# Norm sums moved to split float32r matmuls over aliased buffers, and the fourth query head moved to another PSUM bank with new waits and a new DVE order

A Trainium2 kernel in raw Bass, reviewed for correctness before it was run.

## The reference

~~~python
import math
import jax, jax.numpy as jnp
from jax import lax
import numpy as np
D_MODEL = 1024
BATCH = 1
SEQ = 512
DEPTH = 2
N_MIXERS = 2
N_HEADS = 16
A_LATENT = 128
A_VHEAD = 64
IDX_HEADS = 8
IDX_DIM = 64
TOPK_MAX = 256
Q_BLOCK = 128
B_KV_HEADS = 2
B_HEAD_DIM = 64
WINDOW = 128
D_FF = ((8 * D_MODEL + 3 * 256 - 1) // (3 * 256)) * 256
REL_BUCKETS = 32
REL_MAX_DIST = 128
EPS = 1e-6
A_SIZES = [N_HEADS * A_LATENT, A_LATENT, IDX_HEADS * IDX_DIM, IDX_DIM, IDX_HEADS]
A_IN = sum(A_SIZES)
B_SIZES = [N_HEADS * B_HEAD_DIM, B_KV_HEADS * B_HEAD_DIM, B_KV_HEADS * B_HEAD_DIM]
B_IN = sum(B_SIZES)
N_A_LAYERS = (DEPTH + 1) // 2
N_B_LAYERS = DEPTH // 2
kernel_name = "hybrid_dsa_swa_sink_t5bias_swiglu"
def _split(proj, sizes):
    offs, o = [], 0
    for s in sizes[:-1]:
        o += s
        offs.append(o)
    return jnp.split(proj, offs, axis=-1)
def rms_norm(x, g):
    xf = x.astype(jnp.float32)
    y = xf * lax.rsqrt(jnp.mean(xf * xf, axis=-1, keepdims=True) + EPS)
    return (y * g.astype(jnp.float32)).astype(x.dtype)
def rel_bucket(rel):
    n = jnp.maximum(rel, 0)
    max_exact = REL_BUCKETS // 2
    nf = jnp.maximum(n, max_exact).astype(jnp.float32)
    large = max_exact + (jnp.log(nf / max_exact) / math.log(REL_MAX_DIST / max_exact)
                         * (REL_BUCKETS - max_exact)).astype(jnp.int32)
    large = jnp.minimum(large, REL_BUCKETS - 1)
    return jnp.where(n < max_exact, n, large)
def dsa_mixer(h, w_in, latent_g, w_uv, w_out, rel_bias):
    B, T, _ = h.shape
    H, R = N_HEADS, A_LATENT
    k_sel = min(TOPK_MAX, T // 4)
    nblk = T // Q_BLOCK
    q_lat, c_kv, q_idx, k_idx, w_idx = _split(h @ w_in, A_SIZES)
    q_lat = q_lat.reshape(B, T, H, R)
    q_idx = q_idx.reshape(B, T, IDX_HEADS, IDX_DIM)
    c_kv = rms_norm(c_kv, latent_g)
    w_idx = w_idx * (IDX_HEADS ** -0.5)
    def to_blocks(a):
        return jnp.moveaxis(a.reshape((B, nblk, Q_BLOCK) + a.shape[2:]), 1, 0)
    s_pos = jnp.arange(T)
    def block(args):
        i, qlb, qib, wib = args
        t_pos = i * Q_BLOCK + jnp.arange(Q_BLOCK)
        dots = jnp.einsum('bqjd,bsd->bqjs', qib, k_idx) * (IDX_DIM ** -0.5)
        score = jnp.einsum('bqj,bqjs->bqs', wib, jax.nn.relu(dots)).astype(jnp.float32)
        causal = s_pos[None, :] <= t_pos[:, None]
        score = jnp.where(causal[None], score, -jnp.inf)
        _, idx = lax.top_k(score, k_sel)
        valid = idx <= t_pos[None, :, None]
        kv = jax.vmap(lambda c, ix: c[ix])(c_kv, idx)
        logits = jnp.einsum('bqhr,bqkr->bhqk', qlb, kv).astype(jnp.float32) * (R ** -0.5)
        bias = rel_bias[rel_bucket(t_pos[None, :, None] - idx)]
        logits = logits + jnp.transpose(bias, (0, 3, 1, 2)).astype(jnp.float32)
        logits = jnp.where(valid[:, None], logits, -jnp.inf)
        p = jax.nn.softmax(logits, axis=-1).astype(kv.dtype)
        return jnp.einsum('bhqk,bqkr->bqhr', p, kv)
    o = lax.map(block, (jnp.arange(nblk), to_blocks(q_lat), to_blocks(q_idx), to_blocks(w_idx)))
    o = jnp.moveaxis(o, 0, 1).reshape(B, T, H, R)
    o = jnp.einsum('bthr,hrd->bthd', o, w_uv).reshape(B, T, H * A_VHEAD)
    return o @ w_out
def swa_mixer(h, w_in, b_in, sinks, w_out, b_out, rel_bias):
    B, T, _ = h.shape
    W, G, KV, Dh = WINDOW, N_HEADS // B_KV_HEADS, B_KV_HEADS, B_HEAD_DIM
    nb = T // W
    q, k, v = _split(h @ w_in + b_in, B_SIZES)
    q = q.reshape(B, nb, W, KV, G, Dh)
    k = k.reshape(B, nb, W, KV, Dh)
    v = v.reshape(B, nb, W, KV, Dh)
    def with_prev(a):
        prev = jnp.pad(a, ((0, 0), (1, 0), (0, 0), (0, 0), (0, 0)))[:, :-1]
        return jnp.concatenate([prev, a], axis=2)
    kk, vv = with_prev(k), with_prev(v)
    logits = jnp.einsum('bnqkgd,bnskd->bnkgqs', q, kk).astype(jnp.float32) * (Dh ** -0.5)
    rel = (W + jnp.arange(W))[:, None] - jnp.arange(2 * W)[None, :]
    in_win = (rel >= 0) & (rel < W)
    key_exists = (jnp.arange(nb)[:, None] * W + jnp.arange(2 * W)[None, :] - W) >= 0
    mask = in_win[None] & key_exists[:, None, :]
    bias = rel_bias[rel_bucket(rel)].reshape(W, 2 * W, KV, G)
    logits = logits + jnp.transpose(bias, (2, 3, 0, 1)).astype(jnp.float32)
    logits = jnp.where(mask[None, :, None, None], logits, -jnp.inf)
    sink = jnp.broadcast_to(sinks.reshape(KV, G)[None, None, :, :, None, None].astype(jnp.float32),
                            logits.shape[:-1] + (1,))
    p = jax.nn.softmax(jnp.concatenate([logits, sink], axis=-1), axis=-1)[..., :-1]
    o = jnp.einsum('bnkgqs,bnskd->bnqkgd', p.astype(vv.dtype), vv)
    return o.reshape(B, T, N_HEADS * Dh) @ w_out + b_out
def swiglu(h, w_gate_up, w_down):
    g, u = jnp.split(h @ w_gate_up, 2, axis=-1)
    return (jax.nn.silu(g) * u) @ w_down
def setup_inputs(seed: int = 0) -> dict:
    key = jax.random.key(seed)
    ks = jax.random.split(key, 20)
    f = jnp.float32
    def w(k, shape, fan_in):
        return jax.random.normal(k, shape, f) * (fan_in ** -0.5)
    def gain(k, shape):
        return 1.0 + 0.02 * jax.random.normal(k, shape, f)
    return {
        "x": jax.random.normal(ks[0], (BATCH, SEQ, D_MODEL), f),
        "rel_bias": 0.5 * jax.random.normal(ks[1], (REL_BUCKETS, N_HEADS), f),
        "attn_norm": gain(ks[2], (DEPTH, D_MODEL)),
        "ffn_norm": gain(ks[3], (DEPTH, D_MODEL)),
        "final_norm": gain(ks[4], (D_MODEL,)),
        "a_w_in": w(ks[5], (N_A_LAYERS, D_MODEL, A_IN), D_MODEL),
        "a_latent_norm": gain(ks[6], (N_A_LAYERS, A_LATENT)),
        "a_w_uv": w(ks[7], (N_A_LAYERS, N_HEADS, A_LATENT, A_VHEAD), A_LATENT),
        "a_w_out": w(ks[8], (N_A_LAYERS, N_HEADS * A_VHEAD, D_MODEL), N_HEADS * A_VHEAD),
        "b_w_in": w(ks[9], (N_B_LAYERS, D_MODEL, B_IN), D_MODEL),
        "b_b_in": 0.02 * jax.random.normal(ks[10], (N_B_LAYERS, B_IN), f),
        "b_sinks": 0.5 * jax.random.normal(ks[11], (N_B_LAYERS, N_HEADS), f),
        "b_w_out": w(ks[12], (N_B_LAYERS, N_HEADS * B_HEAD_DIM, D_MODEL), N_HEADS * B_HEAD_DIM),
        "b_b_out": 0.02 * jax.random.normal(ks[13], (N_B_LAYERS, D_MODEL), f),
        "ffn_w_gate_up": w(ks[14], (DEPTH, D_MODEL, 2 * D_FF), D_MODEL),
        "ffn_w_down": w(ks[15], (DEPTH, D_FF, D_MODEL), D_FF),
    }
def reference(x, rel_bias, attn_norm, ffn_norm, final_norm,
              a_w_in, a_latent_norm, a_w_uv, a_w_out,
              b_w_in, b_b_in, b_sinks, b_w_out, b_b_out,
              ffn_w_gate_up, ffn_w_down):
    for layer in range(DEPTH):
        j = layer // N_MIXERS
        h = rms_norm(x, attn_norm[layer])
        if layer % N_MIXERS == 0:
            x = x + dsa_mixer(h, a_w_in[j], a_latent_norm[j], a_w_uv[j], a_w_out[j], rel_bias)
        else:
            x = x + swa_mixer(h, b_w_in[j], b_b_in[j], b_sinks[j], b_w_out[j], b_b_out[j], rel_bias)
        h = rms_norm(x, ffn_norm[layer])
        x = x + swiglu(h, ffn_w_gate_up[layer], ffn_w_down[layer])
    return rms_norm(x, final_norm)
_drawn_inputs = setup_inputs
def setup_inputs(seed=0):
    import zlib
    import numpy as np
    out = dict(_drawn_inputs(seed))
    spreads = {}
    factors = {'ffn_norm': 2.842,
     'final_norm': 8.289,
     'a_latent_norm': 6.796,
     'b_b_in': 21.914,
     'b_sinks': 31.51,
     'b_b_out': 18.451}
    for name, (base, spread) in spreads.items():
        noise = np.random.default_rng([zlib.crc32(name.encode()), seed]).standard_normal(out[name].shape)
        drawn = base * np.exp(spread * noise) if base else spread * noise
        out[name] = __import__('jax').numpy.asarray(drawn.astype(out[name].dtype))
    for name, factor in factors.items():
        out[name] = (out[name] * factor).astype(out[name].dtype)
    return out
~~~

## The kernel before

This version passed the check below.

Parts that the change does not touch are left out, as marked.

~~~python
from contextlib import ExitStack
import numpy as np
import concourse.bass as bass
from concourse import mybir
F32 = mybir.dt.float32
F32R = mybir.dt.float32r
ALU = mybir.AluOpType
ACT = mybir.ActivationFunctionType
P = 128
D = 1024
T = 512
DM = D // P
NB = T // P
FF = 2816
FT = FF // P
H = 16
R = 128
DH = 64
JI = 8
TOPK = 128
BUCKETS, MAX_DIST = 32, 128
EPS = 1e-6
BIG = 1e30
TAKEN = -3e38
A_CKV, A_QI, A_KI = H * R, H * R + R, H * R + R + JI * DH
OFF = [0, P, 3 * P, 6 * P]
CAUSAL = 10 * P
WIN = 7 * P
SIDE = P // 4
OFFB = [0, P + SIDE, 3 * P + 2 * SIDE, 5 * P + 3 * SIDE]
ROW_B_ALL = 7 * P + 4 * SIDE
SINK_AT, SINK_STEP = P, 2 * P + SIDE
C_ID, C_DUP, C_CAUSAL, C_HOT = 0, P, 2 * P, 3 * P
ROW_A, ROW_B = 640, 384
GLEN = ROW_A + ROW_B
C_END = C_HOT + GLEN
# ... lines 37 to 40 left out
SLOT = 2048
AHEAD = 5
KD = FT // 2
CUT_WIDE, CUT_DOWN = (1024, 2048), (768, KD * P)
# ... lines 45 to 55 left out
SQ_BANK = (4, 5, 7)
V_BLOCK = (0, 1, 2, 3, 1, 0, 2, 3)
NORM_SQ = {1: (4, 5), 2: (2, 3), 3: (5, 7), 4: (2, 3)}
B_OUT_BANK = (4, 1, 2, 3, 0, 1, 2, 3)
# ... lines 60 to 76 left out
def trunk(nc, x_in, rel_bias, par_in, a_w_in, a_w_uv, a_w_out, b_w_in, b_sinks, b_w_out,
          w_gate_up, w_down, consts, bias_row, bias_toep, out):
    ctx = ExitStack()
    with ctx:
        def sb(name, shape, dt=F32, where=ctx):
            return where.enter_context(nc.sbuf_tensor(name, shape, dt))
        def sem(name):
            return ctx.enter_context(nc.semaphore(name))
# ... lines 85 to 97 left out
        y_t = sb("y_t", [P, 2, T], F32, ym)
        ym.close()
        pt_m = ExitStack()
        pt = sb("pt", [P, 3, CAUSAL], F32, pt_m)
        pt_m.close()
        xs_hi = sb("xs_hi", [P, DM * T], F32R)
        xs_lo = sb("xs_lo", [P, DM * T], F32R)
        raw = sb("raw", [P, 2, SLOT])
        v_m = ExitStack()
        a_v = sb("a_v", [P, 2, SLOT], F32, v_m)
        v_m.close()
        w_hi = sb("w_hi", [P, 2, SLOT], F32R)
        w_lo = sb("w_lo", [P, 2, SLOT], F32R)
        tab = sb("tab", [P, P])
        ones = sb("ones", [P, P])
        sqm = ExitStack()
        sq_mem = sb("sq_mem", [P, 2 * T], F32, sqm)
        sqm.close()
        toep_m = ExitStack()
        b_toep = sb("b_toep", [P, 2, 2, 2 * P], F32, toep_m)
        toep_m.close()
        mask = sb("mask", [P, CAUSAL - P], F32R)
        ident_r = sb("ident_r", [P, P], F32R)
        ss = sb("ss", [P, T])
        std = sb("std", [P, T])
        rstd = sb("rstd", [P, T])
        sq = sq_mem[:, 0:2 * T].rearrange("p (s n) -> p s n", s=2)
        early = ExitStack()
        x_tok = sb("x_tok", [P, NB, D], F32, early)
        hot = sb("hot", [BUCKETS + 1, GLEN], F32, early)
        g_sb = sb("g_sb", [H, GLEN], F32, early)
        rel_sb = sb("rel_sb", [BUCKETS + 1, H], F32, early)
        par_rows = sb("par_rows", [59, P], F32, early)
        early.close()
        am = ExitStack()
        q_hi = sb("q_hi", [P, H, T], F32R, am)
        q_lo = sb("q_lo", [P, H, T], F32R, am)
        toep = sb("toep", [P, 2, T], F32, am)
        work = sb("work", [P, CAUSAL], F32, am)
        cT_hi = sb("cT_hi", [P, T], F32R, am)
        cT_lo = sb("cT_lo", [P, T], F32R, am)
        rel_m = ExitStack()
        relu = sb("relu", [P, 4, T], F32, rel_m)
        rel_m.close()
        uv_hi = sb("uv_hi", [P, H, DH], F32R, am)
        uv_lo = sb("uv_lo", [P, H, DH], F32R, am)
# ... lines 144 to 146 left out
        top8 = sb("top8", [P, 3, 8], F32, am)
        w_col = sb("w_col", [P, 3, JI], F32, am)
        tab_a = sb("tab_a", [P, 2 * P], F32, am)
        low = sb("low", [P, 2, NB], F32, am)
# ... lines 151 to 194 left out
        ps = ctx.enter_context(nc.psum_tensor("ps", [P, 8, T], F32))
# ... lines 196 to 198 left out
        G_ATTN, G_FFN, G_FINAL, B_IN, B_OUT, G_LAT = (0, 8), (16, 24), 32, 40, 50, 58
        GAIN = [G_ATTN[0], G_FFN[0], G_ATTN[1], G_FFN[1]]
# ... lines 201 to 204 left out
        id_in, tab_in, small_in, sink_in = sem("id_in"), sem("tab_in"), sem("small_in"), sem("sink_in")
        x_in_s = [sem("x_in_fore"), sem("x_in_rear")]
        raw_fore = sem("raw_fore")
        hot_in = sem("hot_in")
        set_up = sem("set_up")
        x_tr = sem("x_tr")
        x_new = sem("x_new")
        sq_done = sem("sq_done")
        ss_done = sem("ss_done")
        xhi_done, xlo_done = sem("xhi_done"), sem("xlo_done")
        ss_zero = sem("ss_zero")
        ss_sum = sem("ss_sum")
        std_done, rstd_done = sem("std_done"), sem("rstd_done")
        par_t, par_done = sem("par_t"), sem("par_done")
        g_mm, g_done, row_out, toep_out = sem("g_mm"), sem("g_done"), sem("row_out"), sem("toep_out")
        kw_done, ki_dup, ki_h, ki_l, w_tr, w_done = (sem(n) for n in
                                                     ("kw_done", "ki_dup", "ki_h", "ki_l", "w_tr", "w_done"))
        qi_h, qi_l = sem("qi_h"), sem("qi_l")
        dots, relu_done, acc_done, acc_zero = sem("dots"), sem("relu_done"), sem("acc_done"), sem("acc_zero")
        craw_done, csq_done, css_sum, cstd_done, crstd_done, cn_done = (
            sem(n) for n in ("craw_done", "csq_done", "css_sum", "cstd_done", "crstd_done", "cn_done"))
        cT_h, cT_l = sem("cT_h"), sem("cT_l")
        id_done, rel_one = sem("id_done"), sem("rel_one")
        av_mm, av_done = sem("av_mm"), sem("av_done")
        qa_done = sem("qa_done")
        topk = sem("topk")
        mask_done = sem("mask_done")
# ... lines 232 to 257 left out
        TAB = 16
# ... lines 259 to 411 left out
        def _(pool):
# ... lines 413 to 417 left out
            def split_lo(n, it=0):
                for half in range(2):
                    split_lo_half(n, half, it)
            nc.gpsimd.memset(ones[:, :], 1.0).then_inc(set_up, 1)
            nc.gpsimd.memset(eps[:, :], EPS).then_inc(set_up, 1)
            nc.gpsimd.memset(ss[:, :], 0.0).then_inc(set_up, 1)
            nc.gpsimd.memset(raw[:, 1, :].rearrange("p (k n) -> p k n", k=DM)[:, :, P + DH + JI:2 * P], 0.0)\
                .then_inc(set_up, 1)
            nc.gpsimd.memset(work[:, :], 0.0).then_inc(set_up, 1)
            for n in range(S_A2 + 2):
                split_lo(n)
                if n == 0:
                    pool.wait_ge(tab_in, TAB)
                    pool.wait_ge(set_up, 5)
                    for i in range(1, NB):
                        d = OFF[i] - P + i * P
                        nc.gpsimd.tensor_tensor(work[:, d:d + P], work[:, d:d + P], causal, ALU.subtract)\
                            .then_inc(acc_zero, 1)
            def q_part(h):
# ... lines 437 to 439 left out
                nc.gpsimd.tensor_tensor(q_lo[:, h, :], q_new[h % 2], q_hi[:, h, :].bitcast(F32),
                                        ALU.subtract).then_inc(ql_done, 1)
            split_lo(S_A2 + 2)
            for h in range(3):
# ... lines 444 to 446 left out
            nc.gpsimd.tensor_tensor(uv_lo[:, :, :], uv_raw[:, :, :], uv_hi[:, :, :].bitcast(F32),
                                    ALU.subtract).then_inc(uvl_done, 1)
            split_lo(S_A2 + 4)
            for h in range(3, 7):
# ... lines 451 to 503 left out
        def _(pe):
            def mm3(dst, wh, wl, xh, xl, start, stop, **kw):
                nc.tensor.matmul(dst, wh, xh, start=start, stop=False, **kw)
                nc.tensor.matmul(dst, wh, xl, start=False, stop=False, **kw)
                return nc.tensor.matmul(dst, wl, xh, start=False, stop=stop, **kw)
            def mm3_two(dst, wh, wl, xh, xl):
                for w, x, first, end in ((wh, xh, True, False), (wh, xl, False, False), (wl, xh, False, True)):
                    for u in range(2):
                        last = nc.tensor.matmul(dst[u], w[u], x[u], start=first, stop=end)
                return last
            def tile(dst, n, it, col, ncol, rhs_hi, rhs_lo, k0=0, nk=DM, start=True, stop=True):
                second = 0 if S_BQ <= n < S_BO else (CUT_DOWN if nk == KD else CUT_WIDE)[0] // ncol
                for k in range(nk):
# ... lines 517 to 522 left out
            def first_tiles(dst, n, e, ks=range(DM)):
                for k in ks:
                    if k in (0, CUT_WIDE[0] // 256):
                        pe.wait_ge(lo_done, 2 * n + 1 + (k > 0))
                    pe.wait_ge(xlo_done, DM * e + k + 1)
                    for u in range(2):
                        c = k * 256 + u * P
                        last = mm3(dst[u], w_hi[:, n % 2, c:c + P], w_lo[:, n % 2, c:c + P],
                                   xh(k), xl(k), k == 0, k == DM - 1)
                        if k == DM - 1:
                            last.then_inc(unit_done, 1)
            def xh(k):
                return xs_hi[:, k * T:(k + 1) * T]
            def xl(k):
                return xs_lo[:, k * T:(k + 1) * T]
            def norm_sum(e):
                pe.wait_ge(ss_done, DM * (e + 1))
                nc.tensor.matmul(ps[:, 6, :], ones[:, :], ss[:, :], start=True, stop=True).then_inc(ss_sum, 1)
            def x_turn(half):
                pe.wait_ge(x_in_s[half], 16 * NB)
                for m in range(half * DM // 2, (half + 1) * DM // 2):
                    if m == 6:
                        pe.wait_ge(g_done, 2)
                    for t in range(NB):
                        last = nc.tensor.transpose(ps[:, m, t * P:(t + 1) * P],
                                                   x_tok[:, t, m * P:(m + 1) * P], ident)
                    last.then_inc(x_tr, 1)
            pe.wait_ge(id_in, 16)
            pe.wait_ge(small_in, 16)
            nc.tensor.transpose(ps[:, 7, 0:59], par_rows[:, :], ident[0:59, 0:59]).then_inc(par_t, 1)
            pe.wait_ge(hot_in, 32)
            pe.wait_ge(rel_one, 1)
            nc.tensor.matmul(ps[0:H, 6, :], rel_sb[:, :], hot[:, 0:T], start=True, stop=True).then_inc(g_mm, 1)
            pe.wait_ge(par_done, 1)
            nc.tensor.matmul(ps[0:H, 7, 0:GLEN - T], rel_sb[:, :], hot[:, T:GLEN], start=True, stop=True).then_inc(g_mm, 1)
            x_turn(0)
            x_turn(1)
            pe.wait_ge(x_new, 2)
            first_tiles((ps[:, 0, :], ps[:, 1, :]), 0, 0)
            pe.wait_ge(x_new, 4)
            tile(ps[:, 2, :], 1, 0, 0, 256, xh, xl)
            pe.wait_ge(set_up, 3)
            norm_sum(0)
            tile(ps[:, 3, :], 1, 0, P, 256, xh, xl)
            tile(ps[:, 5, :], 2, 0, 0, 256, xh, xl)
            pe.wait_ge(kw_done, 2)
            pe.wait_ge(tab_in, TAB)
            nc.tensor.matmul(ps[:, 4, :], dup, kw[0:DH, :], start=True, stop=True).then_inc(ki_dup, 1)
            for i in range(1, NB):
                last = nc.tensor.transpose(ps[:, 7, i * JI:(i + 1) * JI], kw[DH:DH + JI, i * P:(i + 1) * P],
                                           ident[DH:DH + JI, DH:DH + JI])
            last.then_inc(w_tr, 1)
            pe.wait_ge(craw_done, 1)
            tile(ps[:, 0, :], 2, 0, P, 256, xh, xl)
            pe.wait_ge(ki_l, 1)
            for i in range(1, NB):
                h = i - 1
                n = S_A2 + h // 2
                pe.wait_ge(qa_done, h + 1)
                pe.wait_ge(lo_done, 2 * n + 2)
                def dots_two(j):
                    d = h * JI + j
                    if d >= 4:
                        pe.wait_ge(relu_done, d - 2)
                    else:
                        pe.wait_ge(qi_l, d + 2)
# ... lines 589 to 594 left out
                def query(ks):
                    for k in ks:
                        c = k * 256 + (h % 2) * P
                        last = mm3(ps[:, 4 + h % 2, :], w_hi[:, n % 2, c:c + P], w_lo[:, n % 2, c:c + P],
                                   xh(k), xl(k), k == 0, k == DM - 1)
                    return last
                lead = 2 if i == 1 else 0
                if lead:
                    query(range(0, lead))
                dots_two(0)
                dots_two(2)
                query(range(lead, 4 + lead // 2))
                dots_two(4)
                dots_two(6)
                query(range(4 + lead // 2, DM)).then_inc(unit_done, 1)
            pe.wait_ge(csq_done, 1)
            nc.tensor.matmul(ps[:, 6, :], ones[:, :], sq[:, 0, :], start=True, stop=True).then_inc(css_sum, 1)
            pe.wait_ge(relu_done, 3 * JI)
            pe.wait_ge(qa_done, 4)
            tile(ps[:, 3, :], S_A2 + 1, 0, P, 256, xh, xl)
            def q_tile(v, i):
                pe.wait_ge(qa_done, 4 * i + v + 3)
                tile(ps[:, v, :], S_A2 + 2 + v // 2, i, (v % 2) * P, 256, xh, xl)
            with pe.Fori(0, 2) as i:
                for v in range(4):
                    q_tile(v, i)
            for v in range(3):
                q_tile(v, 2)
            def out_first(s0, hi, lo, done, ks, per=1):
                for k in ks:
                    pe.wait_ge(done, per * (k + 1))
                    pe.wait_ge(lo_done, 2 * s0 + 2)
# ... lines 627 to 632 left out
            def out_rest(s0, e, hi, lo, m0=2):
                for m in range(m0, DM):
                    if m >= 4:
                        pe.wait_ge(x_new, DM * e + m - 3)
                    tile(ps[:, m % 4, :], s0 + m // 2, 0, (m % 2) * P, 256,
                         lambda k: hi[:, k, :], lambda k: lo[:, k, :])
            def values(j):
# ... lines 640 to 645 left out
                mm3(ps[:, 4 + s, :], cT_hi[:, s * P:(s + 1) * P], cT_lo[:, s * P:(s + 1) * P],
                    uv_hi[:, h0:h0 + 8, :], uv_lo[:, h0:h0 + 8, :], True, True).then_inc(av_mm, 1)
            def logits(k):
                if k == 0:
                    pe.wait_ge(cT_l, 1)
                    pe.wait_ge(qa_done, H + 1)
                    pe.wait_ge(id_done, 1)
                    pe.wait_ge(mask_done, 3)
# ... lines 654 to 666 left out
            def turn(h):
                for s in (2, 3, 1, 0):
# ... lines 669 to 673 left out
                    if h == 0 and s == 0:
                        pe.wait_ge(qa_done, H + 2)
                    if s in (1, 2):
                        pe.wait_ge(nrm_done, 3 * h + 4 - s)
# ... lines 678 to 719 left out
            def feed_forward(layer, e, s_gu, s_d):
# ... lines 721 to 753 left out
                def y_sums(g):
                    pe.wait_ge(ss_done, DM * 5 + g)
                    for t in (2 * g, 2 * g + 1):
                        last = nc.tensor.matmul(ps[:, 6, t:t + 1], ss[:, t * P:(t + 1) * P], ones[:, 0:1],
                                                start=True, stop=True)
                    last.then_inc(ss_sum, 1)
                def y_sums_last():
                    pe.wait_ge(std_done, 5)
                    pe.wait_ge(ss_done, DM * 5 - 1)
                    for t in (2, 3):
                        nc.tensor.matmul(ps[:, 6, t:t + 1], ss[:, t * P:(t + 1) * P], ones[:, 0:1],
                                         start=t == 2, stop=False, skip_group_check=True)
                    pe.wait_ge(sq_done, DM * 5 + 1)
                    for t in (2, 3):
                        last = nc.tensor.matmul(ps[:, 6, t:t + 1], sq[:, 1, t * P:(t + 1) * P], ones[:, 0:1],
                                                start=False, stop=True, skip_group_check=True)
                    last.then_inc(ss_sum, 1)
                def last_tile(g):
                    half = slice(g * T // 2, (g + 1) * T // 2)
# ... lines 773 to 929 left out
        def _(act):
# ... lines 931 to 933 left out
            def split_half(n, half, it=0, after=0):
                if half == 0 and n == 0:
                    act.wait_ge(raw_fore, 16)
                elif half == 0 or n == 0:
# ... lines 938 to 941 left out
                    if n >= 2:
                        act.wait_ge(unit_done, after)
                nc.scalar.copy(pieces(w_hi, n)[half], pieces(raw, n)[half]).then_inc(hi_done, 1)
            def split_after(m, it=0):
                split_hi(m + 2, it, units_through(m) + (1 if is_down(m) else 2) * 2 * it)
            def new_x(e, m, par, gain=None):
                c = DM * e + m
                n0 = held(act, c + 1)
                n1 = held(act, c - 1)
                act.wait_ge(tab_in, TAB)
                act.wait_ge(x_new, n0)
                if gain is not None:
                    nc.scalar.activation(xs_hi_m(m), x[:, m, :], ACT.Copy,
                                         scale=params[:, bass.ds(gain + m, 1)]).then_inc(xhi_done, 1)
                if e > 0 or m >= 2:
                    act.wait_ge(tab_in, TAB)
                    act.wait_ge(ss_done, n1)
                nc.scalar.activation(ps[:, NORM_SQ[e][par], :], x[:, m, :], ACT.Square).then_inc(sq_done, 1)
            def xs_hi_m(m):
                return xs_hi[:, bass.ds(m * T, T)]
            def norm(e):
                act.wait_ge(ss_sum, e + 1)
                nc.scalar.activation(std[:, :], ps[:, 6, :], ACT.Sqrt, bias=eps[:, 0:1], scale=1.0 / D)\
                    .then_inc(std_done, 1)
            def load_table(func):
                nc.scalar.activation(spare[:, 0:1], eps[:, :], func)
            act.dma_start(hot[:, :], consts[0:BUCKETS + 1, C_HOT:C_END]).then_inc(hot_in, 16)
            act.dma_start(rel_sb[0:BUCKETS, :], rel_bias).then_inc(hot_in, 16)
            for half in range(2):
                c = slice(half * T, (half + 1) * T)
                for t in (1, 3):
                    act.dma_start(x_tok[:, t, c], x_in[0, t * P:(t + 1) * P, c]).then_inc(x_in_s[half], 16)
            act.wait_ge(set_up, 4)
            load_table(ACT.Sqrt)
            act.wait_ge(par_done, 1)
            for m in range(DM):
                act.wait_ge(x_tr, m + 1)
                nc.scalar.activation(xs_hi_m(m), ps[:, m, :], ACT.Copy,
                                     scale=params[:, GAIN[0] + m:GAIN[0] + m + 1]).then_inc(xhi_done, 1)
                if m in (1, 5):
                    split_half(0, m // 4)
            split_hi(1)
            for m in range(DM):
                act.wait_ge(x_new, DM if m < 3 else m + 1)
                if m >= 3:
                    act.wait_ge(ss_done, m - 2)
                nc.scalar.activation(ps[:, SQ_BANK[m % 3], :], x[:, m, :], ACT.Square).then_inc(sq_done, 1)
            split_after(0)
            norm(0)
            def index_head(u, unit, bank):
                act.wait_ge(unit_done, unit)
                nc.scalar.copy(qi_hi[:, u, :], ps[:, bank, :]).then_inc(qi_h, 1)
            index_head(0, 2, 1)
            index_head(3, 3, 2)
            split_after(1)
            index_head(1, 5, 5)
            act.wait_ge(ki_dup, 1)
            nc.scalar.copy(ki_hi, ps[:, 4, :]).then_inc(ki_h, 1)
            index_head(2, 6, 0)
            split_after(2)
            def q_head(h):
                act.wait_ge(qa_done, h + 3)
                nc.scalar.copy(q_hi[:, h, :], q_new[h % 2]).then_inc(qh_done, 1)
            act.wait_ge(craw_done, 1)
            act.wait_ge(ss_done, DM)
            nc.scalar.activation(sq[:, 0, :], c_raw, ACT.Square).then_inc(csq_done, 1)
            for i in range(1, NB):
                for j in range(JI):
                    d = (i - 1) * JI + j
                    act.wait_ge(dots, d + 1)
                    if d >= 4:
                        act.wait_ge(acc_done, d - 3)
                    nc.scalar.activation(relu[:, d % 4, 0:(i + 1) * P], ps[:, (d + 2) % 4, 0:(i + 1) * P],
                                         ACT.Relu).then_inc(relu_done, 1)
                if i == 2:
                    split_after(S_A2)
# ... lines 1018 to 1023 left out
            act.wait_ge(cn_done, 1)
            nc.scalar.copy(cT_hi[:, :], c_nrm).then_inc(cT_h, 1)
            act.wait_ge(uv_full, 16)
            act.wait_ge(acc_done, 3 * JI)
            nc.scalar.copy(uv_hi[:, :, :], uv_raw[:, :, :]).then_inc(uvh_done, 1)
            act.wait_ge(id_in, 16)
            nc.scalar.copy(ident_r[:, :], ident).then_inc(id_done, 1)
            q_head(2)
            split_after(S_A2 + 1)
# ... lines 1033 to 1041 left out
            def value(j):
                s, h0 = V_BLOCK[j], 8 * (j // 4)
                act.wait_ge(av_mm, j + 1)
                nc.scalar.copy(v_slot(h0, s), ps[:, 4 + s, :]).then_inc(av_done, 1)
            def split_late(n, half, pairs):
                act.wait_ge(raw_full[n % 2], 32 * (n // 2 + 1))
                act.wait_ge(o_done, pairs)
                nc.scalar.copy(pieces(w_hi, n)[half], pieces(raw, n)[half]).then_inc(hi_done, 1)
            def turned_fore(h):
                act.wait_ge(pt_done, 3 * h + 3)
                if h >= 3:
                    act.wait_ge(o_done, (h - 3) // 2 + 1)
                nc.scalar.copy(pt[:, h % 3, 0:4 * P], ps[:, 3, :]).then_inc(pt_copied[0], 1)
            def exponents(k):
                par = k % 2
# ... lines 1057 to 1061 left out
            def heads_hi(p):
                act.wait_ge(o_done, p + 1)
                nc.scalar.copy(oT_hi[:, p, :], ps[:, 6 + p % 2, :]).then_inc(oTh_done, 1)
            def normalise_first(h):
                act.wait_ge(rinv_done, h + 1)
# ... lines 1067 to 1084 left out
                    exponents(k)
                if k in (10, 13):
                    split_late(S_AO, k // 13, H // 4)
            for half in range(2):
                split_late(S_AO + 1, half, H // 2)
            def out_proj(s0, e):
                with act.Fori(0, 2) as i:
                    for v in range(2):
                        split_after(s0 + v, i)
                        for u in range(2):
                            new_x(e, 2 * v + u + 4 * i, u, GAIN[e])
            def feed_forward(layer, e, s_gu, s_d):
                norm(e)
                load_table(ACT.Silu)
                def ff_tile(j, it=0):
                    split_after(s_gu + j, it)
                    t = FT * layer + j + 2 * it
                    act.wait_ge(gate_done, t + 1)
                    nc.scalar.activation(silu[:, :], gate[:, :], ACT.Silu).then_inc(silu_done, 1)
                    n0 = held(act, t + 1)
                    act.wait_ge(tab_in, TAB)
                    act.wait_ge(glu_done, n0)
                    nc.scalar.copy(act_hi[:, j + 2 * it, :], glu[:, j % 2, :]).then_inc(ah_done, 1)
                with act.Fori(0, (FT - 2) // 2) as i:
                    ff_tile(0, i)
# ... lines 1110 to 1135 left out
                else:
                    nc.scalar.copy(spare[:, 1:2], eps[:, :]).then_inc(y_copied, 2)
                    down_tile(0)
                    down_tile(1)
# ... lines 1140 to 1142 left out
                down_tile(DM - 2)
                if e + 1 < 4:
                    down_tile(DM - 1)
            def y_copy(m, par):
                n0 = held(act, m + 1)
                act.wait_ge(tab_in, TAB)
                act.wait_ge(y_tr, n0)
                nc.scalar.copy(y_tok[:, :, bass.ds(m * P, P)],
                               ps[:, par, :].rearrange("p (t c) -> p t c", t=NB)).then_inc(y_copied, 1)
            load_table(ACT.Sqrt)
            out_proj(S_AO, 1)
            feed_forward(0, 1, S_F0, S_D0)
            norm(2)
            load_table(ACT.Exp)
            split_after(S_BK)
            for a in range(2):
                act.wait_ge(kvr_done, a + 1)
                nc.scalar.activation(kv[:, a, :], bq_raw[:, a, :], ACT.Identity,
                                     bias=params[:, B_IN + 8 + a:B_IN + 9 + a]).then_inc(kvb_done, 1)
            act.wait_ge(kvb_done, 1)
            nc.scalar.copy(bk_hi[:, :], kv[:, 0, :]).then_inc(bkh_done, 1)
            act.wait_ge(nqb_done, 1)
            def b_q(j):
                if j >= 2:
                    act.wait_ge(blg_done, 4 * (j - 1))
# ... lines 1168 to 1173 left out
            act.wait_ge(v_tr, 1)
            nc.scalar.copy(b_v[:, :, :], ps[:, 7, :].rearrange("p (s c) -> p s c", s=NB)).then_inc(v_done, 1)
            def b_heads_hi(h):
                act.wait_ge(bo_done, h + 1)
                nc.scalar.copy(bo_hi[:, h, :], ps[:, 7, :]).then_inc(boh_done, 1)
            def b_normalise_first(k, a):
                act.wait_ge(brinv_done, k + 1)
                at = b_prob[:, k % 3, a, 0:P]
                nc.scalar.activation(at, at, ACT.Copy, scale=b_rinv[:, k % 3, a, 0:1]).then_inc(bnrm0_done[a], 1)
            def b_turned_fore(h, a):
                act.wait_ge(bpt_done, 4 * h + 2 * a + 1)
                if h >= 2:
                    act.wait_ge(bo_done, h - 1)
                nc.scalar.copy(bpt[:, h % 2, a, 0:4 * P], ps[:, 5, :]).then_inc(bpt_copied[0], 1)
            def b_sinks_in(k, a):
                j = k + a * (H // 2)
# ... lines 1190 to 1234 left out
            def last_half(g):
# ... lines 1236 to 1238 left out
                if g == 0:
                    act.wait_ge(ss_done, DM * 5 - 2)
                    nc.scalar.activation(sq[:, 1, half], x[:, m, half], ACT.Square).then_inc(sq_done, 1)
                    act.wait_ge(y_tr, DM - 2)
# ... lines 1243 to 1250 left out
                if g == 0:
                    last_copy()
                act.wait_ge(ss_sum, 5 + g)
                nc.scalar.activation(std[:, 2 * g:2 * g + 2], ps[:, 6, 2 * g:2 * g + 2], ACT.Sqrt,
                                     bias=eps[:, 0:1], scale=1.0 / D).then_inc(std_done, 1)
# ... lines 1256 to 1270 left out
        def _(dve):
            def lo_part(dst, src, hi, done):
                nc.vector.tensor_tensor(dst, src, hi, ALU.subtract).then_inc(done, 1)
            def new_x(e, m, par, gain=None):
                c = DM * e + m
                if gain is not None:
                    dve.wait_ge(xhi_done, c + 1)
                    nc.vector.scalar_tensor_tensor(xs_lo[:, bass.ds(m * T, T)], x[:, m, :],
                                                   params[:, bass.ds(gain + m, 1)],
                                                   xs_hi[:, bass.ds(m * T, T)].bitcast(F32),
                                                   ALU.mult, ALU.subtract).then_inc(xlo_done, 1)
                dve.wait_ge(sq_done, c + 1)
                if not (isinstance(c, int) and c == 0):
                    dve.wait_ge(ss_done, c)
                nc.vector.tensor_tensor(ss[:, :], ss[:, :], ps[:, NORM_SQ[e][par], :], ALU.add).then_inc(ss_done, 1)
            def norm(e):
                dve.wait_ge(std_done, e + 1)
                nc.vector.reciprocal(rstd[:, :], std[:, :]).then_inc(rstd_done, 1)
                nc.vector.memset(ss[:, :], 0.0).then_inc(ss_zero, 1)
                dve.wait_ge(rstd_done, e + 1)
                dve.wait_ge(ss_zero, e + 1)
            nc.vector.memset(rel_sb[BUCKETS:BUCKETS + 1, :], 1.0).then_inc(rel_one, 1)
            nc.vector.memset(rsum[:, :, :], 0.0).then_inc(qa_done, 2)
            nc.vector.memset(top8[:, :, :], 0.0).then_inc(topk, 1)
            dve.wait_ge(par_t, 1)
            nc.vector.tensor_copy(params[:, :], ps[:, 7, 0:59]).then_inc(par_done, 1)
            dve.wait_ge(par_done, 1)
            nc.vector.tensor_scalar(nq_bias[:, :], params[:, B_IN:B_IN + DM], -float(DH) ** -0.5, None, ALU.mult)\
                .then_inc(nqb_done, 1)
# ... lines 1300 to 1302 left out
            for m in range(DM):
                dve.wait_ge(xhi_done, m + 1)
                nc.vector.scalar_tensor_tensor(xs_lo[:, m * T:(m + 1) * T], ps[:, m, :],
                                               params[:, GAIN[0] + m:GAIN[0] + m + 1],
                                               xs_hi[:, m * T:(m + 1) * T].bitcast(F32),
                                               ALU.mult, ALU.subtract).then_inc(xlo_done, 1)
                nc.vector.tensor_copy(x[:, m, :], ps[:, m, :]).then_inc(x_new, 1)
            dve.wait_ge(set_up, 3)
            for m in range(DM):
                dve.wait_ge(sq_done, m + 1)
                if m:
                    dve.wait_ge(ss_done, m)
                nc.vector.tensor_tensor(ss[:, :], ss[:, :], ps[:, SQ_BANK[m % 3], :], ALU.add).then_inc(ss_done, 1)
            norm(0)
            def index_lo(u, at, bank):
# ... lines 1318 to 1324 left out
            nc.vector.tensor_tensor(kw[0:DH, :], ps[0:DH, 3, :], rstd[0:DH, :], ALU.mult).then_inc(kw_done, 1)
            nc.vector.tensor_copy(kw[DH:DH + JI, :], ps[DH:DH + JI, 3, :]).then_inc(kw_done, 1)
            index_lo(1, 3, 5)
            dve.wait_ge(ki_h, 1)
            lo_part(ki_lo, ps[:, 4, :], ki_hi.bitcast(F32), ki_l)
            dve.wait_ge(w_tr, 1)
            nc.vector.tensor_copy(w_col[:, :, :].rearrange("p i j -> p (i j)"), ps[:, 7, JI:4 * JI])\
                .then_inc(w_done, 1)
            index_lo(2, 4, 0)
            def q_scale(h, bank, par):
                dve.wait_ge(unit_done, U_A2 + 1 + h)
                if not (isinstance(h, int) and h < 2):
                    dve.wait_ge(ql_done, h - 1)
                nc.vector.scalar_tensor_tensor(q_new[par], ps[:, bank, :], -float(R) ** -0.5, rstd[:, :],
                                               ALU.mult, ALU.mult).then_inc(qa_done, 1)
            def topk_round(r):
                for i in range(1, NB):
                    n0 = held(dve, 6 * r + 1)
                    dve.wait_ge(acc_done, 3 * JI)
                    dve.wait_ge(topk, n0)
                    nc.vector.max(top8[:, i - 1, :], work[:, OFF[i] - P:OFF[i] - P + (i + 1) * P])\
                        .then_inc(topk, 1)
                for i in range(1, NB):
                    row = work[:, OFF[i] - P:OFF[i] - P + (i + 1) * P]
                    n0 = held(dve, 6 * r + 1 + i)
                    dve.wait_ge(acc_done, 3 * JI)
                    dve.wait_ge(topk, n0)
                    nc.vector.match_replace(out=row, in_to_replace=top8[:, i - 1, :], in_values=row,
                                            imm_value=TAKEN).then_inc(topk, 1)
            dve.wait_ge(sink_in, 16)
            nc.vector.tensor_scalar(nsink[:, :], sink[:, :], -1.0, None, ALU.mult).then_inc(sink_done, 1)
            dve.wait_ge(w_done, 1)
            dve.wait_ge(acc_zero, 3)
            for i in range(1, NB):
                n = (i + 1) * P
                row = work[:, OFF[i] - P:OFF[i] - P + n]
                for j in range(JI):
                    d = (i - 1) * JI + j
                    dve.wait_ge(relu_done, d + 1)
                    if j:
                        dve.wait_ge(acc_done, d)
                    nc.vector.scalar_tensor_tensor(row, relu[:, d % 4, 0:n], w_col[:, i - 1, j:j + 1], row,
                                                   ALU.mult, ALU.add).then_inc(acc_done, 1)
                q_scale(i - 1, 4 + (i - 1) % 2, (i - 1) % 2)
            dve.wait_ge(cstd_done, 1)
            nc.vector.reciprocal(std[:, :], std[:, :]).then_inc(crstd_done, 1)
            dve.wait_ge(crstd_done, 1)
            nc.vector.scalar_tensor_tensor(c_nrm, c_raw, params[:, G_LAT:G_LAT + 1], std[:, :],
                                           ALU.mult, ALU.mult).then_inc(cn_done, 1)
            dve.wait_ge(cT_h, 1)
            lo_part(cT_lo[:, :], c_nrm, cT_hi[:, :].bitcast(F32), cT_l)
            for r in range(4):
                topk_round(r)
            q_scale(3, 3, 1)
            with dve.Fori(0, 2) as it:
                for v in range(4):
                    topk_round(4 * it + v + 4)
                    q_scale(4 * it + v + 4, v, v % 2)
            topk_round(12)
            q_scale(12, 0, 0)
            topk_round(13)
            topk_round(14)
            q_scale(13, 1, 1)
            topk_round(15)
            q_scale(14, 2, 0)
            dve.wait_ge(topk, 6 * TOPK // 8 + 1)
            for i in range(1, NB):
# ... lines 1392 to 1561 left out
            def last_half(g):
# ... lines 1563 to 1566 left out
                if g == 0:
                    dve.wait_ge(sq_done, DM * 5)
                    dve.wait_ge(ss_done, DM * 5 - 1)
                    nc.vector.tensor_tensor(ss[:, half], ss[:, half], sq[:, 1, half], ALU.add).then_inc(ss_done, 1)
                else:
                    dve.wait_ge(x_new, DM * 5 + 1)
# ... lines 1573 to 1584 left out
_INS = ['x', 'rel_bias', 'parameter_rows', 'a_w_in', 'a_w_uv', 'a_w_out', 'b_w_in', 'b_sinks', 'b_w_out',
# ... lines 1586 to 1590 left out
def kernel(**inputs):
# ... lines 1592 to 1597 left out
    for name in _INS:
        a = np.ascontiguousarray(inputs[name])
        arrays[f"in_{name}"] = a
        args.append(nc.dram_tensor(f"in_{name}", a.shape, F32, kind="ExternalInput").ap())
    arrays["in_tables"] = tables()
    args.append(nc.dram_tensor("in_tables", (P, C_END), F32, kind="ExternalInput").ap())
    args.append(nc.dram_tensor("bias_row", (H, GLEN), F32, kind="Internal").ap())
    args.append(nc.dram_tensor("bias_toep", (H, P, T), F32, kind="Internal").ap())
    args.append(nc.dram_tensor("out_x", (1, T, D), F32, kind="ExternalOutput").ap())
# ... lines 1607 to 1610 left out
~~~

## The change

The cross-partition sum of squares in the RMS norms that use `norm_sum` (e = 0 to 3) becomes two float32r matmuls over a high and a low part, in place of one fp32 matmul. ScalarE makes `ss_hi` and VectorE makes `ss_lo`, and the two parts share the memory of `std` and `rstd`, so only `ones_r` and `pad` take new space. Query head 3 is written to PSUM bank 7, which is idle once the index weights are copied out. TensorE can then start that head without waiting for the last ReLUs, and VectorE scales it one top-k round earlier.

~~~diff
--- before.py
+++ after.py
@@ -118,10 +118,16 @@
         toep_m.close()
         mask = sb("mask", [P, CAUSAL - P], F32R)
         ident_r = sb("ident_r", [P, P], F32R)
         ss = sb("ss", [P, T])
+        ss_m = ExitStack()
+        ss_hi = sb("ss_hi", [P, T], F32R, ss_m)
+        ss_lo = sb("ss_lo", [P, T], F32R, ss_m)
+        ss_m.close()
         std = sb("std", [P, T])
         rstd = sb("rstd", [P, T])
+        ones_r = sb("ones_r", [P, P], F32R)
+        pad = sb("pad", [P, P])
         sq = sq_mem[:, 0:2 * T].rearrange("p (s n) -> p s n", s=2)
         early = ExitStack()
         x_tok = sb("x_tok", [P, NB, D], F32, early)
         hot = sb("hot", [BUCKETS + 1, GLEN], F32, early)
@@ -213,8 +219,9 @@
         ss_done = sem("ss_done")
         xhi_done, xlo_done = sem("xhi_done"), sem("xlo_done")
         ss_zero = sem("ss_zero")
         ss_sum = sem("ss_sum")
+        one_done, ssh_done, ssl_done = sem("one_done"), sem("ssh_done"), sem("ssl_done")
         std_done, rstd_done = sem("std_done"), sem("rstd_done")
         par_t, par_done = sem("par_t"), sem("par_done")
         g_mm, g_done, row_out, toep_out = sem("g_mm"), sem("g_done"), sem("row_out"), sem("toep_out")
         kw_done, ki_dup, ki_h, ki_l, w_tr, w_done = (sem(n) for n in
@@ -535,10 +542,13 @@
                 return xs_hi[:, k * T:(k + 1) * T]
             def xl(k):
                 return xs_lo[:, k * T:(k + 1) * T]
             def norm_sum(e):
-                pe.wait_ge(ss_done, DM * (e + 1))
-                nc.tensor.matmul(ps[:, 6, :], ones[:, :], ss[:, :], start=True, stop=True).then_inc(ss_sum, 1)
+                pe.wait_ge(one_done, 1)
+                pe.wait_ge(ssh_done, e + 1)
+                nc.tensor.matmul(ps[:, 6, :], ones_r[:, :], ss_hi[:, :], start=True, stop=False)
+                pe.wait_ge(ssl_done, e + 1)
+                nc.tensor.matmul(ps[:, 6, :], ones_r[:, :], ss_lo[:, :], start=False, stop=True).then_inc(ss_sum, 1)
             def x_turn(half):
                 pe.wait_ge(x_in_s[half], 16 * NB)
                 for m in range(half * DM // 2, (half + 1) * DM // 2):
                     if m == 6:
@@ -560,9 +570,8 @@
             pe.wait_ge(x_new, 2)
             first_tiles((ps[:, 0, :], ps[:, 1, :]), 0, 0)
             pe.wait_ge(x_new, 4)
             tile(ps[:, 2, :], 1, 0, 0, 256, xh, xl)
-            pe.wait_ge(set_up, 3)
             norm_sum(0)
             tile(ps[:, 3, :], 1, 0, P, 256, xh, xl)
             tile(ps[:, 5, :], 2, 0, 0, 256, xh, xl)
             pe.wait_ge(kw_done, 2)
@@ -608,11 +617,10 @@
                 dots_two(6)
                 query(range(4 + lead // 2, DM)).then_inc(unit_done, 1)
             pe.wait_ge(csq_done, 1)
             nc.tensor.matmul(ps[:, 6, :], ones[:, :], sq[:, 0, :], start=True, stop=True).then_inc(css_sum, 1)
-            pe.wait_ge(relu_done, 3 * JI)
-            pe.wait_ge(qa_done, 4)
-            tile(ps[:, 3, :], S_A2 + 1, 0, P, 256, xh, xl)
+            pe.wait_ge(w_done, 1)
+            tile(ps[:, 7, :], S_A2 + 1, 0, P, 256, xh, xl)
             def q_tile(v, i):
                 pe.wait_ge(qa_done, 4 * i + v + 3)
                 tile(ps[:, v, :], S_A2 + 2 + v // 2, i, (v % 2) * P, 256, xh, xl)
             with pe.Fori(0, 2) as i:
@@ -958,8 +966,11 @@
                     act.wait_ge(ss_done, n1)
                 nc.scalar.activation(ps[:, NORM_SQ[e][par], :], x[:, m, :], ACT.Square).then_inc(sq_done, 1)
             def xs_hi_m(m):
                 return xs_hi[:, bass.ds(m * T, T)]
+            def norm_hi(e):
+                act.wait_ge(ss_done, DM * (e + 1))
+                nc.scalar.copy(ss_hi[:, :], ss[:, :]).then_inc(ssh_done, 1)
             def norm(e):
                 act.wait_ge(ss_sum, e + 1)
                 nc.scalar.activation(std[:, :], ps[:, 6, :], ACT.Sqrt, bias=eps[:, 0:1], scale=1.0 / D)\
                     .then_inc(std_done, 1)
@@ -972,8 +983,9 @@
                 for t in (1, 3):
                     act.dma_start(x_tok[:, t, c], x_in[0, t * P:(t + 1) * P, c]).then_inc(x_in_s[half], 16)
             act.wait_ge(set_up, 4)
             load_table(ACT.Sqrt)
+            nc.scalar.copy(ones_r[:, :], ones[:, :]).then_inc(one_done, 1)
             act.wait_ge(par_done, 1)
             for m in range(DM):
                 act.wait_ge(x_tr, m + 1)
                 nc.scalar.activation(xs_hi_m(m), ps[:, m, :], ACT.Copy,
@@ -985,8 +997,9 @@
                 act.wait_ge(x_new, DM if m < 3 else m + 1)
                 if m >= 3:
                     act.wait_ge(ss_done, m - 2)
                 nc.scalar.activation(ps[:, SQ_BANK[m % 3], :], x[:, m, :], ACT.Square).then_inc(sq_done, 1)
+            norm_hi(0)
             split_after(0)
             norm(0)
             def index_head(u, unit, bank):
                 act.wait_ge(unit_done, unit)
@@ -1093,8 +1106,9 @@
                         split_after(s0 + v, i)
                         for u in range(2):
                             new_x(e, 2 * v + u + 4 * i, u, GAIN[e])
             def feed_forward(layer, e, s_gu, s_d):
+                norm_hi(e)
                 norm(e)
                 load_table(ACT.Silu)
                 def ff_tile(j, it=0):
                     split_after(s_gu + j, it)
@@ -1151,8 +1165,9 @@
                                ps[:, par, :].rearrange("p (t c) -> p t c", t=NB)).then_inc(y_copied, 1)
             load_table(ACT.Sqrt)
             out_proj(S_AO, 1)
             feed_forward(0, 1, S_F0, S_D0)
+            norm_hi(2)
             norm(2)
             load_table(ACT.Exp)
             split_after(S_BK)
             for a in range(2):
@@ -1283,8 +1298,12 @@
                 if not (isinstance(c, int) and c == 0):
                     dve.wait_ge(ss_done, c)
                 nc.vector.tensor_tensor(ss[:, :], ss[:, :], ps[:, NORM_SQ[e][par], :], ALU.add).then_inc(ss_done, 1)
             def norm(e):
+                dve.wait_ge(ss_done, DM * (e + 1))
+                dve.wait_ge(ssh_done, e + 1)
+                nc.vector.tensor_tensor(ss_lo[:, :], ss[:, :], ss_hi[:, :].bitcast(F32), ALU.subtract)\
+                    .then_inc(ssl_done, 1)
                 dve.wait_ge(std_done, e + 1)
                 nc.vector.reciprocal(rstd[:, :], std[:, :]).then_inc(rstd_done, 1)
                 nc.vector.memset(ss[:, :], 0.0).then_inc(ss_zero, 1)
                 dve.wait_ge(rstd_done, e + 1)
@@ -1372,11 +1391,12 @@
             nc.vector.scalar_tensor_tensor(c_nrm, c_raw, params[:, G_LAT:G_LAT + 1], std[:, :],
                                            ALU.mult, ALU.mult).then_inc(cn_done, 1)
             dve.wait_ge(cT_h, 1)
             lo_part(cT_lo[:, :], c_nrm, cT_hi[:, :].bitcast(F32), cT_l)
-            for r in range(4):
+            for r in range(3):
                 topk_round(r)
-            q_scale(3, 3, 1)
+            q_scale(3, 7, 1)
+            topk_round(3)
             with dve.Fori(0, 2) as it:
                 for v in range(4):
                     topk_round(4 * it + v + 4)
                     q_scale(4 * it + v + 4, v, v % 2)
~~~

## The check

The check is the build for the chip, then a run in the instruction-level simulator with its race detector on. The run must end, and the outputs must be finite and agree with the reference within bounds. The ways it can end:

A. it passes
B. a data race: two accesses to the same memory (SBUF, PSUM or DRAM) that nothing orders, a PSUM bank conflict among them
C. a semaphore race: a wait that different increments can meet, or an increment or clear that is not ordered with a wait and can change what the wait sees
D. deadlock or hang: instructions wait on each other for ever, whether the build finds the cycle, the simulator stops, or the run times out
E. NaN or inf turns up in an output or on the way
F. wrong values: finite, but they differ from the reference by more than the check allows
G. a read of memory that was never written or still holds another tile's data, or an access out of bounds
H. the build refuses the kernel: no space, an operand or instruction that the hardware rules do not allow, or a check of the builder such as low-precision accumulation
I. the chip stops the program with an error

## The review, before the run

**Query heads after the index dots (least trusted).** The old code ran `pe.wait_ge(relu_done, 3 * JI)` and `pe.wait_ge(qa_done, 4)` before head 3. The new code waits only for `w_done` and writes bank 7. For bank 7 alone that is right. Its last use is the `w_tr` transposes, which VectorE reads before `w_done`.

The removed wait also protected the heads that follow, because `q_tile(v, 0)` writes banks 0 to 3. Those banks hold dots, which ScalarE reads through `ps[:, (d + 2) % 4, 0:(i + 1) * P]`. In the last row d = 20, 21, 22, 23 lie in banks 2, 3, 0, 1.

TensorE's strongest remaining wait on those reads is in `dots_two(6)` with d = 22. It waits for `relu_done` 20, which covers d up to 19.

`q_tile` waits for `qa_done` at `4 * i + v + 3`. The `rsum` memset adds 2, so `q_scale(h)` brings the count to h + 3. On trip i = 0:
- v = 0, bank 0: count 3 is `q_scale(0)`. VectorE has then seen only ReLUs 0 to 7, and d = 22 is not covered.
- v = 1, bank 1: count 4 is `q_scale(1)`. ReLUs 0 to 15 are covered, and d = 23 is not.
- v = 2, bank 2: count 5 is `q_scale(2)`, after all 24. Safe.
- v = 3, bank 3: count 6 is `q_scale(3)`. Safe.

The other wait in `tile` is on the weights. Stage S_A2+2 is split by ScalarE under `if i == 2: split_after(S_A2)`, after ReLU 15 and before ReLUs 16 to 23. Pool's low part follows that split, so `lo_done` does not cover d = 22 or 23. `csq_done` is posted before any ReLU, and `w_done` is earlier still.

So TensorE's writes of heads 4 and 5 into banks 0 and 1 are not ordered after ScalarE's reads of d = 22 and 23. The head 3 tile puts some microseconds between them, so values would probably be right in a normal run. Time is not an order, though. The Trainium skill's "PSUM — Partial Sum Buffer" page also makes such an overlap in one bank a collision.

**`ss_hi` over `std`, `ss_lo` over `rstd`.** Each is 2048 bytes, and `ss_m` closes before `std` is allocated.
- ScalarE writes `std` after `ss_sum`, posted by the second matmul, which waits for `ssl_done`. Both readers of `ss_hi` are finished by then.
- VectorE writes `rstd` after `std_done`, so after the matmul over `ss_lo`.
- On the next norm, `norm_hi` waits for `ss_done` `DM * (e + 1)`. That comes after the old reciprocal; the latent norm's use of `std` ends at `cn_done`, on which ScalarE waits.
- Old readers of `rstd` lead through the layer's data to that norm's `ss_done`.

**`ss` cleared.** The memset follows `std_done`, hence `ssh_done` and `ssl_done`. Safe.

**`ones`, `ones_r`.** ScalarE copies after `set_up` 4, and `one_done` carries that order to TensorE. The later fp32 `css_sum` matmul therefore keeps its order despite the removed `set_up` wait.

**Counts.** `ssh_done`, `ssl_done` and `ss_sum` each rise once per norm, e = 0 to 3, against e + 1. ScalarE runs `norm_hi` directly before `norm`, except for `split_after(0)`, so no cycle appears.

**Bank 7 later.** The `values` blocks reuse it after the q tiles, where TensorE has waited for `qa_done` well above 6. Safe.

**VectorE order.** `q_scale(3, 7, 1)` after three top-k rounds leaves the `topk` counts in the same order.

**Dtypes and numerics.** F32R outputs from a copy and a subtract follow existing patterns such as `uv_hi` and `lo_part`. High plus low keeps most of fp32. The bank 6 group has one start and one stop.

**Space.** The change adds 1 KiB per partition. The hidden allocations prevent an exact sum, but refusal looks unlikely.

Chances: A 11%, B 80%, C 2%, D 2%, E 0.5%, F 1.5%, G 1%, H 1.5%, I 0.5%.

Forecast: B.

## The result

The version failed with a data race.

~~~text
PsumBankConflict: PSUM bank conflict (core 0): PE WRITE(ps) and the earlier Activation READ(ps) both use PSUM bank 0, partitions 0-31, and nothing orders them: the earlier instruction is Activation instruction #68 and engine PE is only synchronized with Activation instructions through #65. Two engines may not access one 2048-byte PSUM bank within the same 32-partition quadrant at the same time, reads included and whether or not their bytes overlap (here partitions 0-127 on Activation and 0-127 on PE): the bank is one single-ported RAM per partition and the hardware does not arbitrate. On trn2 the NEFF runs to completion and NRT reports TRAINIUM_NC_ERROR_TYPE_PSUM_COLLISION (NRT_EXEC_COMPLETED_WITH_ERR, code 1004), a colliding read can return corrupted data and a colliding Activation or DVE write is mostly dropped; measured for every pairing of a PE write, an Activation read or write and a DVE read or write in one block, clean across quadrants and across banks. Order the two with a semaphore wait, or put them on different banks. (neuron-cc's scheduler fences such pairs, in a pass concourse does not run; Tile serializes the accesses to each PSUM bank.)
Prior Instruction I-4686 : ACT Activation wait:S[acc_done]>=19 out=[dt.float32@relu_set+1024:[[2048, 128], [1, 512]]] in=[dt.float32@ps_set:[[4096, 128], [1, 512]], 0, 1, 0] func=ActivationFunctionType.Relu  update:S[relu_done]++1
Current Instruction I-1312 :  PE Matmult wait:S[lo_done]>=R[PE_tmp_1309] out=[dt.float32@ps_set:[[4096, 128], [1, 512]]] in=[dt.float32r@xs_hi_set:[[4096, 128], [1, 512]], dt.float32r@w_hi_set+2048:[[4096, 128], [1, 128]]] start_tensor_calc=True stop_tensor_calc=False tile_size=(128, 128) tile_position=(0, 0) 
~~~

## The repair

A later version passed the same check. Against the failing version:

~~~diff
--- before.py
+++ after.py
@@ -614,18 +614,19 @@
                 dots_two(2)
                 query(range(lead, 4 + lead // 2))
                 dots_two(4)
                 dots_two(6)
                 query(range(4 + lead // 2, DM)).then_inc(unit_done, 1)
             pe.wait_ge(csq_done, 1)
             nc.tensor.matmul(ps[:, 6, :], ones[:, :], sq[:, 0, :], start=True, stop=True).then_inc(css_sum, 1)
             pe.wait_ge(w_done, 1)
             tile(ps[:, 7, :], S_A2 + 1, 0, P, 256, xh, xl)
+            pe.wait_ge(relu_done, 3 * JI)
             def q_tile(v, i):
                 pe.wait_ge(qa_done, 4 * i + v + 3)
                 tile(ps[:, v, :], S_A2 + 2 + v // 2, i, (v % 2) * P, 256, xh, xl)
             with pe.Fori(0, 2) as i:
                 for v in range(4):
                     q_tile(v, i)
             for v in range(3):
                 q_tile(v, 2)
             def out_first(s0, hi, lo, done, ks, per=1):
~~~

## Why

**The fault.** The change replaced two waits before query head 3 in the TensorE program:

- before: `pe.wait_ge(relu_done, 3 * JI)` and `pe.wait_ge(qa_done, 4)`, then `tile(ps[:, 3, :], S_A2 + 1, 0, P, 256, xh, xl)`
- after: `pe.wait_ge(w_done, 1)`, then `tile(ps[:, 7, :], S_A2 + 1, 0, P, 256, xh, xl)`

For bank 7 the new wait is enough. The old `relu_done` wait also protected banks 0 to 3 for the query heads that follow, and for banks 0 and 1 nothing took over that work.

**The two instructions.** ScalarE's ReLU waits for `acc_done` at `d - 3`. The message shows `S[acc_done]>=19`, so d = 22. Its source is `ps[:, (d + 2) % 4, 0:(i + 1) * P]`, and 24 % 4 is bank 0. Its destination slot 22 % 4 = 2 is the printed `relu_set+1024`.

The matmul starts a group in bank 0, uses column 0 of a weight slot, and holds its `lo_done` count in a register. That fits `q_tile(0, i)` inside `pe.Fori(0, 2)`. On trip 1 it would wait for `qa_done` 7, which is `q_scale(4)`. VectorE reaches that only after it has waited for all 24 ReLUs. The conflict is therefore on trip 0.

**What TensorE had waited for.**

- `dots_two(6)` for the last row has d = 2 * 8 + 6 = 22 and waits for `relu_done` 20, which covers d up to 19.
- `q_tile(0, 0)` waits for `qa_done` 3. The `rsum` memset gives 2, so the third is `q_scale(0)`, and VectorE had then waited only for `relu_done` 8.
- `w_done` is posted by VectorE before its accumulation loop, and `csq_done` by ScalarE before its ReLU loop. Neither covers a ReLU.

The tool's numbers agree. If d = 22 is Activation #68 and the last row's ReLUs are consecutive, d = 19 is #65, the limit the message gives. The `lo_done` wait on the matmul brought nothing later.

By the same count, `q_tile(1, 0)` writes bank 1 after `qa_done` 4, which is `q_scale(1)` and covers 16 ReLUs. The read of d = 23 from bank 1 was also unordered. The tool names only the bank 0 pair. Heads in banks 2 and 3 wait for `q_scale(2)` and `q_scale(3)`, which follow all 24 ReLUs.

**The repair.** It puts `pe.wait_ge(relu_done, 3 * JI)` after the head 3 tile and before the `q_tile` loop. Count 24 can be met only when every ReLU has completed, so all ReLU reads of banks 0 to 3 end before any query head writes there. This is a true order and a cure. Head 3 may still start early in bank 7.

`pe.wait_ge(qa_done, 4)` was not put back, and the repaired version passed, so its removal was not part of the fault. The norm split, `ones_r`, `pad`, the aliases over `std` and `rstd`, the dropped `set_up` wait and the new place of `q_scale(3, 7, 1)` all remain in the repaired version. They have nothing to do with it.

**Not settled.** The message calls the read the earlier access, but does not say how much time lay between it and the write. No run shows whether the outputs of the failing version would have been right.

## On a chip

It could do harm: the Trainium skill's "PSUM — Partial Sum Buffer" page states that a TensorE write overlapping a ScalarE read in the same bank and quadrant raises a collision error, and that the reads mostly return wrong data. Here the damaged read would be a ReLU of the index scores that feed the top-k choice. Whether the two overlap in time on a chip depends on how late the last ReLUs run behind the head 3 tile, which was not run.

## The review in hindsight

The review forecast B and named the failing pair: the write of head 4 into bank 0 against the ReLU read of d = 22. The deciding step was "The removed wait also protected the heads that follow, because `q_tile(v, 0)` writes banks 0 to 3". It did not stop once bank 7 had been shown safe for head 3, but asked what else the removed wait had been holding back.

It then took each remaining wait as a number of ReLUs covered: 20 from `dots_two(6)`, 8 from `q_scale(0)` and 16 from `q_scale(1)`. Its limit of d = 19 is consistent with the tool's statement that TensorE is synchronized only through Activation #65. It also separated the unordered heads in banks 0 and 1 from those in banks 2 and 3. It rightly refused to let the time taken by the head 3 tile stand for an order.

## What to carry to other kernels

When an instruction moves to another bank and its wait is replaced, list every later instruction on that engine which relied on the old wait, and count what each still waits for. A wait that one instruction no longer needs may be the only order for the ones behind it; here the repair put it back below the head 3 tile. Turn each remaining wait into the last index it covers and compare that with the last access to the bank. Work that happens to lie between two accesses gives no order.
